# Convolution, feed-forward, attention and top-two mixture-of-experts layers in float32

A Trainium2 kernel in raw Bass, and a series of changes to it. Each change is traced through the code, then its result is given.

The sync engine streams weight blocks into six `raw` slots; the scalar engine copies each after the 48 of `w_ada` into `whi`, the vector or GpSimd engine puts the remainder in `wlo`, and the tensor engine forms each product from three matmuls on these halves. The last part routes tokens to eight experts in `round_of(r)`, with up to three more rounds for experts that hold more than 128 tokens. A round has 42 blocks and seven chunks: `gate(c)` and `up(c)` fill PSUM banks, Silu writes `sg`, a multiply writes `am`, `turn(c)` transposes `am` into `ps[6]`, and `down(c)` accumulates in `ps[4]` and `ps[5]`. Semaphores carry the chunk from engine to engine: `e_silu`, `e_a`, `e_t`, `e_hi` and `e_lo` each rise once per chunk, while `used`, `hi_made` and `raw_free` pace the weight blocks. While a round runs, `result_hi` and `result_lo_part` take the previous round's sums out of `ps[4]` and `ps[5]`, and `scatter` and `add_scattered` add them to `macc`.

## The inputs

The reference program's inputs, by name, type and shape:

~~~text
x: float32 [1, 256, 1024]
c: float32 [1, 1024]
ctx: float32 [1, 256, 1024]
c_ctx: float32 [1024]
e_ada_w: float32 [1, 1024, 6144]
e_ada_b: float32 [1, 6144]
e_norm1: float32 [1, 1024]
e_norm2: float32 [1, 1024]
e_w_in: float32 [1, 1024, 2560]
e_hy_short: float32 [1, 3, 2304]
e_hy_w1: float32 [1, 33, 64]
e_hy_b1: float32 [1, 64]
e_hy_freq: float32 [1, 64]
e_hy_w2: float32 [1, 64, 64]
e_hy_b2: float32 [1, 64]
e_hy_w3: float32 [1, 64, 1536]
e_hy_skip: float32 [1, 768]
e_w_out: float32 [1, 1024, 1024]
e_ffn_wg: float32 [1, 1024, 2816]
e_ffn_wu: float32 [1, 1024, 2816]
e_ffn_wd: float32 [1, 2816, 1024]
o_ada_w: float32 [1, 1024, 6144]
o_ada_b: float32 [1, 6144]
o_norm1: float32 [1, 1024]
o_norm2: float32 [1, 1024]
o_w_in: float32 [1, 1024, 2304]
o_q_norm: float32 [1, 64]
o_k_norm: float32 [1, 64]
o_sink: float32 [1, 8]
o_sc_conv: float32 [1, 3, 512]
o_w_out: float32 [1, 1024, 1024]
o_router_w: float32 [1, 1024, 8]
o_router_b: float32 [1, 8]
o_moe_wg: float32 [1, 8, 1024, 3584]
o_moe_wu: float32 [1, 8, 1024, 3584]
o_moe_wd: float32 [1, 8, 3584, 1024]
~~~

## The kernel

This version passes the check below. Parts that the changes do not touch are left out, as marked.

~~~python
from contextlib import ExitStack
import numpy as np
import concourse.bass as bass
from concourse import mybir
F32 = mybir.dt.float32
F32R = mybir.dt.float32r
I32 = mybir.dt.int32
ACT = mybir.ActivationFunctionType
ALU = mybir.AluOpType
AX = mybir.AxisListType
P = 128
D = 1024
KT = D // P
L = 256
T = 2 * L
EPS = 1e-6
HY = 768
HT = HY // P
HALF = HY // 2
FF_PAIRS = 2816 // 256
NEXP = 8
CHUNK = 512
NCH = 3584 // CHUNK
ROUND_BLOCKS = 6 * NCH
OVER = 3
NTAB = NEXP + OVER + 1
RAW = 6
SPLIT = 3
BLK = 2048
POOL_SLOT = 5
ADA_BLOCKS = 48
WIN, WOUT, FFN = 10, 4, 6 * FF_PAIRS
OWIN, OWOUT = 9, 4
J_WIN = 0
J_WOUT = J_WIN + WIN
J_FFN = J_WOUT + WOUT
J_OWIN = J_FFN + FFN
J_OWOUT = J_OWIN + OWIN
J_MOE = J_OWOUT + OWOUT
WIN_TILES = [18, 19] + [s + 2 * i + a for i in range(3) for s in (6, 12, 0) for a in range(2)]
OWIN_TILES = [4, 5, 0, 1, 2, 3] + [6 + s + i for i in range(4) for s in (4, 8, 0)]
VEC = {}
# ... lines 43 to 50 left out
NVEC = _columns()
HEADS = [h for i in range(4) for h in (i, i + 4)]
ROUND = 1.5 * 2 ** 23
TURN = (6.28125, float(2 * np.pi - 6.28125))
def gate_block(c):
    return 6 * c - 2 if c else 0
def down_block(c):
    return 6 * c + 8 if c < NCH - 1 else ROUND_BLOCKS - 2
class Steps:
    def __init__(self, engine, sem):
        self.engine, self.sem, self.n = engine, sem, 0
    def step(self, instruction):
        instruction.then_inc(self.sem, 1)
        self.n += 1
        self.engine.wait_ge(self.sem, self.n)
def block_at(j, turn=0, per=0):
    b = ADA_BLOCKS + j
    uses = b // RAW + 1
    return b % RAW, (uses + turn * (per // RAW) if per else uses)
def build(nc, a, out):
    ctx = ExitStack()
    with ctx:
        def sb(name, shape, dt=F32, where=ctx):
            return where.enter_context(nc.sbuf_tensor(name, shape, dt))
        def sem(name):
            return ctx.enter_context(nc.semaphore(name))
# ... lines 77 to 199 left out
        ps = [ctx.enter_context(nc.psum_tensor(f"ps{i}", [P, 512], F32)) for i in range(8)]
# ... lines 201 to 239 left out
        ut_copy = sem("ut_copy")
        fn_ab = sem("fn_ab")
        fn_abc = sem("fn_abc")
        m_ps = sem("m_ps")
        m_z = sem("m_z")
        m_hi = sem("m_hi")
        m_ready = sem("m_ready")
        x_ps = sem("x_ps")
        x_prod = sem("x_prod")
        x_spec = sem("x_spec")
        skips = sem("skips")
        o_ps = sem("o_ps")
        res_done = sem("res_done")
        ff_silu = sem("ff_silu")
        ff_a = sem("ff_a")
        ff_hi = sem("ff_hi")
        ff_lo = sem("ff_lo")
        ff_d = sem("ff_d")
        ff_added = sem("ff_added")
        q_ps = sem("q_ps")
        q_sq = sem("q_sq")
        q_raw = sem("q_raw")
        q_ms = sem("q_ms")
        q_root = sem("q_root")
        q_n = sem("q_n")
        q_rot = sem("q_rot")
        q_done = sem("q_done")
        v_copy = sem("v_copy")
        v_ps = sem("v_ps")
        v_done = sem("v_done")
        s_gc = sem("s_gc")
        s_hx = sem("s_hx")
        s_y = sem("s_y")
        a_s = sem("a_s")
        a_ctx = sem("a_ctx")
        a_loc = sem("a_loc")
        a_max = sem("a_max")
        a_sink = sem("a_sink")
        a_exp = sem("a_exp")
        a_p = sem("a_p")
        a_t = sem("a_t")
        a_tc = sem("a_tc")
        a_o = sem("a_o")
        r_lg = sem("r_lg")
        r_sub = sem("r_sub")
        r_exp = sem("r_exp")
        r_sel = sem("r_sel")
        r_pos = sem("r_pos")
        r_tab = sem("r_tab")
        t_ps = sem("t_ps")
        t_hi = sem("t_hi")
        t_lo = sem("t_lo")
        misc = sem("misc")
        misc_free = sem("misc_free")
        hot_made = sem("hot_made")
        down_zero = sem("down_zero")
        g_hi = sem("g_hi")
        e_silu = sem("e_silu")
        e_a = sem("e_a")
        e_t = sem("e_t")
        e_hi = sem("e_hi")
        e_lo = sem("e_lo")
        e_yhi = sem("e_yhi")
        e_y = sem("e_y")
        y_done = sem("y_done")
        stored = sem("stored")
        dve_s = sem("dve_s")
        block = ctx.enter_context(nc.Block())
        def oin_free(n):
            if n < 6:
                return (v_copy, 1) if n == 1 else (q_raw, max(n, 1))
            return (s_gc, s_hx, s_y)[(n - 6) % 3], (n - 6) // 3 + 1
        def col(name, i=0, n=1):
            at = VEC[name].start + i
            return vec[:, at:at + n]
        def half(ap):
            return ap.rearrange("p (s t) -> p s t", s=2)
        def split_block(j):
            return whi[:, j % SPLIT, :], wlo[:, j % SPLIT, :]
        @block.sync
        def _(sp):
            def load(slot, uses, src, n=BLK):
                if not (isinstance(uses, int) and uses == 1):
                    sp.wait_ge(raw_free[slot], uses - 1)
                sp.dma_start(raw[:, slot, 0:n], src).then_inc(raw_loaded[slot], 16)
            def at(src, i):
                return src[bass.ds(i, 1)].rearrange("a p n -> p (a n)")
            for s in range(RAW):
                load(s, 1, a["w_ada"][s])
            with sp.Fori(1, ADA_BLOCKS // RAW) as r:
                for s in range(RAW):
                    load(s, r + 1, at(a["w_ada"], r * RAW + s))
            for j in range(WIN):
                load(*block_at(J_WIN + j), a["w_in"][j])
            for j in range(WOUT):
                load(*block_at(J_WOUT + j), a["w_out"][j])
            with sp.Fori(0, FF_PAIRS) as r:
                for s in range(6):
                    load(*block_at(J_FFN + s, r, 6), at(a["w_ffn"], r * 6 + s), BLK // 2)
            for j in range(OWIN):
                load(*block_at(J_OWIN + j), a["w_oin"][j])
            for j in range(OWOUT):
                load(*block_at(J_OWOUT + j), a["w_oout"][j])
            def round_of(r, expert):
                for i in range(ROUND_BLOCKS):
                    load(*block_at(J_MOE + i, r, ROUND_BLOCKS), at(a["w_moe"], expert * ROUND_BLOCKS + i))
            with sp.Fori(0, NEXP) as r:
                round_of(r, r)
            sp.wait_ge(r_tab, 1)
            crowded = sp.value_load(infoi[0:1, 0:1], min_val=0, max_val=OVER)
            with sp.Fori(NEXP, NEXP + OVER) as r:
# ... lines 351 to 356 left out
        def _(pe):
            mm = nc.tensor.matmul
            def wait_block(j, turn=0, per=0):
                slot, uses = block_at(j, turn, per)
                pe.wait_ge(raw_free[slot], uses)
            def three(dst, w, x, start, stop):
                mm(dst, w[0], x[0], start=start, stop=False)
                mm(dst, w[0], x[1], start=False, stop=False)
                return mm(dst, w[1], x[0], start=False, stop=stop)
            def hidden(k, n):
                return hhi[:, k, 0:n], hlo[:, k, 0:n]
            def weights(j, at):
                return whi[:, j % SPLIT, at:at + P], wlo[:, j % SPLIT, at:at + P]
# ... lines 370 to 419 left out
            def norm_mean(n, s, width):
                pe.wait_ge(n_sum, 7 * n + 7)
                if n == 0:
                    pe.wait_ge(f_il1, 1)
                mm(ps[6][:, 0:width], mean[:], s[:, 0:width], start=True, stop=True).then_inc(n_mean, 1)
            norm_mean(0, ssum0, T)
            modulation(4, 8, 3, 4)
            def transpose_u(c):
                pe.wait_ge(u_made, c + 1)
                if c >= 2:
                    pe.wait_ge(ut_copy, c - 1)
                for s in range(4):
                    m = nc.tensor.transpose(ps[4 + c % 2][:, s * P:(s + 1) * P], u[:, c, s * P:(s + 1) * P], ident[:])
                m.then_inc(ut_ps, 1)
# ... lines 434 to 555 left out
            def qk_rotate(y):
                pe.wait_ge(q_n, y + 1)
                if y == 2:
                    pe.wait_ge(q_done, 1)
                mm(ps[6 + y % 2][:], rot[:], qn[:, y], start=True, stop=True).then_inc(q_rot, 1)
            def transpose_v():
                pe.wait_ge(v_copy, 1)
                for s in range(4):
                    m = nc.tensor.transpose(ps[5][:, s * P:(s + 1) * P], vt[:, s * P:(s + 1) * P], ident[:])
                m.then_inc(v_ps, 1)
# ... lines 566 to 629 left out
            for t in range(2):
                for k in range(KT):
                    m = mm(ps[6][:, t * NEXP:(t + 1) * NEXP], ht[:, k, t * P:(t + 1) * P], rw[:, k, :],
                           start=(k == 0), stop=(k == KT - 1))
            m.then_inc(r_lg, 1)
            for t in range(2):
                for h in range(2):
                    for i in range(4):
                        m = nc.tensor.transpose(ps[2 * t + h][:, i * P:(i + 1) * P],
                                                ht[:, 4 * h + i, t * P:(t + 1) * P], ident[:])
                    m.then_inc(t_ps, 1)
            pe.wait_ge(r_sel, 1)
            mm(ps[7][:, 0:8], tri[:, 0], sel[:, 0], start=True, stop=True)
            mm(ps[7][:, 8:16], tri[:, 1], sel[:, 0], start=True, stop=False)
            mm(ps[7][:, 8:16], tri[:, 0], sel[:, 1], start=False, stop=True)
            mm(ps[7][:, 16:24], tri[:, 1], sel[:, 0], start=True, stop=False)
            mm(ps[7][:, 16:24], tri[:, 1], sel[:, 1], start=False, stop=True).then_inc(r_pos, 1)
            def gather(h, made):
                pe.wait_ge(hot_made, made)
                for kk in range(4):
                    k = 4 * h + kk
                    for i in range(4):
                        src = hklo if i % 2 else hkhi
                        m = mm(ps[7][:, kk * P:(kk + 1) * P], src[:, i // 2, k * P:(k + 1) * P], hot[:, i // 2],
                               start=(i == 0), stop=(i == 3))
                m.then_inc(misc, 1)
            def scatter(q):
                for kk in range(2):
                    k = 2 * q + kk
                    mm(ps[7][:, kk * L:(kk + 1) * L], yhi[:, k * P:(k + 1) * P], hott[:], start=True, stop=False)
                    m = mm(ps[7][:, kk * L:(kk + 1) * L], ylo[:, k * P:(k + 1) * P], hott[:], start=False, stop=True)
                m.then_inc(misc, 1)
            pe.wait_ge(t_lo, 4)
            gather(0, 1)
            pe.wait_ge(misc_free, 1)
            gather(1, 1)
            def round_of(r):
                def block_wait(i):
                    wait_block(J_MOE + i, r, ROUND_BLOCKS)
                    return J_MOE + i
                def rhs(j, at):
                    return whi[:, j % SPLIT, at:at + CHUNK], wlo[:, j % SPLIT, at:at + CHUNK]
                def chunk_in(c, first, bank):
                    for h in range(2):
                        j = block_wait(first + h)
                        for kk in range(4):
                            k = 4 * h + kk
                            w = rhs(j, kk * CHUNK)
                            mm(ps[bank][:], ghi[:, k], w[0], start=(k == 0), stop=False)
                            mm(ps[bank][:], ghi[:, k], w[1], start=False, stop=False)
                            m = mm(ps[bank][:], glo[:, k], w[0], start=False, stop=(k == KT - 1))
                        m.then_inc(used, 1)
                def gate(c):
                    if c == 0:
                        pe.wait_ge(misc_free, 7 * r + 2)
                    pe.wait_ge(e_a, NCH * r + max(c - 1, 0))
                    chunk_in(c, gate_block(c), c % 2)
                def up(c):
                    chunk_in(c, gate_block(c) + 2, 2 + c % 2)
                def turn(c):
                    pe.wait_ge(e_a, NCH * r + c + 1)
                    pe.wait_ge(e_lo, NCH * r + c)
                    for i in range(4):
                        m = nc.tensor.transpose(ps[6][:, i * P:(i + 1) * P], am[:, i * P:(i + 1) * P], ident[:])
                    m.then_inc(e_t, 1)
                def down(c):
                    pe.wait_ge(e_lo, NCH * r + c + 1)
                    if c == 0:
                        pe.wait_ge(e_y, r + 1)
                    for h in range(2):
                        j = block_wait(down_block(c) + h)
                        for i in range(4):
                            f, n = 2 * h + i // 2, i % 2
                            w = rhs(j, (i // 2) * D + n * CHUNK)
                            mm(ps[4 + n][:], athi[:, f], w[0], start=(c == 0 and f == 0), stop=False)
                            mm(ps[4 + n][:], athi[:, f], w[1], start=False, stop=False)
                            m = mm(ps[4 + n][:], atlo[:, f], w[0], start=False, stop=(c == NCH - 1 and f == 3))
                        m.then_inc(used, 1)
                def spare(i):
                    pe.wait_ge(misc_free, 2 + 7 * r + i)
                for c in range(NCH):
                    gate(c)
                    if c:
                        turn(c - 1)
                    up(c)
                    if c == NCH - 1:
                        spare(5)
                        gather(0, r + 2)
                    if c:
                        down(c - 1)
                    if c == 0:
                        pe.wait_ge(e_y, r + 1)
                    if c < 4:
                        spare(c)
                        scatter(c)
                    if c == 4:
                        spare(4)
                        for t in range(2):
                            nc.tensor.transpose(ps[7][:, t * P:(t + 1) * P], hot[:, t].bitcast(F32), ident[:])
                        for t in range(2):
                            m = mm(ps[7][:, 256:257], hot[:, t].bitcast(F32), cw[:, t:t + 1],
                                   start=(t == 0), stop=(t == 1))
                        m.then_inc(misc, 1)
                turn(NCH - 1)
                spare(6)
                gather(1, r + 2)
                down(NCH - 1)
            with pe.Fori(0, NEXP) as r:
                round_of(r)
            crowded = pe.value_load(infoi[0:1, 0:1], min_val=0, max_val=OVER)
            with pe.Fori(NEXP, NEXP + OVER) as r:
                with pe.If(r < crowded + NEXP):
                    round_of(r)
            pe.wait_ge(e_y, crowded + (NEXP + 1))
            for q in range(4):
                pe.wait_ge(misc_free, crowded * 7 + (2 + 7 * NEXP + q))
                scatter(q)
        @block.scalar
        def _(act):
            def copy(dst, src, scale=1.0):
                return nc.scalar.activation(dst, src, ACT.Copy, scale=scale)
            def split(j, turn=0, per=0, n=BLK):
                slot, uses = block_at(j, turn, per)
                act.wait_ge(raw_loaded[slot], uses * 16)
                if per or j >= SPLIT:
                    act.wait_ge(used, turn * per + (j - SPLIT + 1) if per else j - SPLIT + 1)
                copy(whi[:, j % SPLIT, 0:n], raw[:, slot, 0:n]).then_inc(hi_made, 1)
            done = [0]
            def until(j_end):
                while done[0] < j_end:
                    j = done[0]
                    split(j, n=BLK // 2 if J_FFN <= j < J_OWIN else BLK)
                    done[0] += 1
# ... lines 763 to 781 left out
            def norm_act(n, src, ready, sqb, rs, width, h_free, full=None):
                for d in range(KT):
                    act.wait_ge(*ready(d))
                    if d >= 2:
                        act.wait_ge(n_sum, 7 * n + max(1, d - 2))
                    nc.scalar.activation(sqb[:, d % 2, 0:width], src[:, d, 0:width], ACT.Square).then_inc(n_sq, 1)
                act.wait_ge(n_mean, n + 1)
# ... lines 789 to 807 left out
                def copy_u(c):
                    act.wait_ge(ut_ps, c + 1)
                    copy(utok[:, :, c * P:(c + 1) * P],
                         ps[4 + c % 2][:].rearrange("p (s c) -> p s c", s=4)).then_inc(ut_copy, 1)
# ... lines 812 to 834 left out
            def silu(turn):
                for q in range(2):
                    act.wait_ge(ff_lo, turn)
                    nc.scalar.activation(sil[:, q], ps[q][:], ACT.Silu).then_inc(ff_silu, 1)
            def split_a(turn):
                for q in range(2):
                    act.wait_ge(ff_a, turn + q + 1)
                    copy(ahi[:, q], sil[:, q]).then_inc(ff_hi, 1)
# ... lines 843 to 858 left out
            def qk_root(y):
                act.wait_ge(q_ms, y + 1)
                act.wait_ge(q_n, y) if y else None
                nc.scalar.activation(rr[:], ps[4 + y % 2][:], ACT.Sqrt, bias=eps[:]).then_inc(q_root, 1)
# ... lines 863 to 872 left out
                elif n < 6:
                    y, at = n // 2, (n % 2) * L
                    nc.scalar.activation(qsq[:, y, at:at + L], src[:, 0:L], ACT.Square).then_inc(q_sq, 1)
                    copy(qraw[:, y, at:at + L], src[:, 0:L]).then_inc(q_raw, 1)
                elif (n - 6) % 3 == 0:
                    if n > 6:
                        act.wait_ge(s_hx, (n - 6) // 3)
                    copy(gcs[:], src[:, 0:L]).then_inc(s_gc, 1)
                if n == 4:
                    qk_root(0)
                if n == 7:
                    qk_root(1)
                if n == 9:
                    qk_root(2)
            act.wait_ge(used, J_OWOUT)
            act.wait_ge(s_y, 4)
            copy(hhi[:, 4:8, 0:L], ysc[:]).then_inc(m_hi, 1)
            for b in range(2):
                for x in range(8):
                    g = 8 * b + x
                    act.wait_ge(a_s, g + 1)
                    copy(sc[:, x, L:T], ps[x % 4][:, L:T], 0.125).then_inc(a_ctx, 1)
                act.wait_ge(a_max, b + 1)
                nc.scalar.activation(esink[:], esink[:], ACT.Exp).then_inc(a_sink, 1)
                for x in range(8):
                    nc.scalar.activation(sc[:, x], sc[:, x], ACT.Exp, bias=nmax[:, x:x + 1],
                                         accum_out=ssm[:, x:x + 1]).then_inc(a_exp, 1)
                for x in range(8):
                    g = 8 * b + x
                    act.wait_ge(a_t, g + 1)
                    if g >= 2:
                        act.wait_ge(a_o, g - 1)
                    copy(pt[:, x % 2], ps[4 + x % 2][:].rearrange("p (s c) -> p s c", s=4)).then_inc(a_tc, 1)
                act.wait_ge(a_o, 8 * b + 8)
                copy(hhi[:, 0:4, b * P:(b + 1) * P],
                     ps[6 + b][:].rearrange("p (k c) -> p k c", k=4)).then_inc(m_hi, 1)
            for j in range(OWOUT):
                act.wait_ge(used, J_OWOUT + j + 1)
                until(min(J_OWOUT + j + 4, J_MOE))
            norm_act(3, res, lambda d: (res_done, 16 + d + 1), sq, rstd, L, J_MOE, full=ht)
            act.wait_ge(r_sub, 1)
            nc.scalar.activation(ex[:], ex[:], ACT.Exp).then_inc(r_exp, 1)
            for i in range(4):
                act.wait_ge(t_ps, i + 1)
                copy(hkhi[:, i // 2, (i % 2) * 512:(i % 2) * 512 + 512], ps[i][:]).then_inc(t_hi, 1)
            def split_gathered(h, count, gathered):
                act.wait_ge(misc, count)
                copy(ghi[:, 4 * h:4 * h + 4, :], ps[7][:].rearrange("p (k c) -> p k c", k=4)).then_inc(g_hi, 1)
            split_gathered(0, 1, 0)
            split_gathered(1, 2, 0)
            def result_hi():
                for n in range(2):
                    nc.scalar.activation(yhi[:, n * CHUNK:(n + 1) * CHUNK], ps[4 + n][:], ACT.Identity,
                                         scale=wslot[:]).then_inc(e_yhi, 1)
            act.wait_ge(zeroed, 4)
            act.wait_ge(down_zero, 1)
            def round_of(r):
                def chunk_hi(c):
                    act.wait_ge(e_t, NCH * r + c + 1)
                    copy(athi[:], ps[6][:].rearrange("p (k c) -> p k c", k=4)).then_inc(e_hi, 1)
                for x in range(ROUND_BLOCKS):
                    if x == 3:
                        act.wait_ge(used, r * ROUND_BLOCKS + J_MOE)
                        act.wait_ge(misc_free, 7 * r + 2)
                        result_hi()
                    for c in range(NCH):
                        if x == gate_block(c) + 4:
                            act.wait_ge(used, r * ROUND_BLOCKS + (J_MOE + gate_block(c) + 2))
                            act.wait_ge(e_a, NCH * r + c)
                            nc.scalar.activation(sg[:], ps[c % 2][:], ACT.Silu).then_inc(e_silu, 1)
                        if c < NCH - 1 and x == down_block(c):
                            chunk_hi(c)
                    if x == 30:
                        act.wait_ge(misc, 7 * r + 7)
                        copy(hott[:], ps[7][:, 0:L])
                        copy(wslot[:], ps[7][:, L:L + 1]).then_inc(misc_free, 1)
                    if x == 40:
                        split_gathered(0, 7 * r + 8, r)
                    split(J_MOE + x, r, ROUND_BLOCKS)
                chunk_hi(NCH - 1)
                split_gathered(1, 7 * r + 9, r)
            with act.Fori(0, NEXP) as r:
                round_of(r)
            crowded = act.value_load(infoi[0:1, 0:1], min_val=0, max_val=OVER)
            with act.Fori(NEXP, NEXP + OVER) as r:
                with act.If(r < crowded + NEXP):
                    round_of(r)
            act.wait_ge(used, crowded * ROUND_BLOCKS + (NEXP * ROUND_BLOCKS + J_MOE))
            result_hi()
        @block.vector
        def _(dve):
            vv = nc.vector
            own = Steps(dve, dve_s)
            def split(j, turn=0, per=0, n=BLK):
                slot, uses = block_at(j, turn, per)
                if slot == POOL_SLOT:
                    return
                dve.wait_ge(hi_made, turn * per + (j + 1) if per else j + 1)
                vv.tensor_tensor(wlo[:, j % SPLIT, 0:n], raw[:, slot, 0:n], whi[:, j % SPLIT, 0:n].bitcast(F32),
                                 ALU.subtract).then_inc(raw_free[slot], 1)
            done = [0]
            def until(j_end):
                while done[0] < j_end:
                    j = done[0]
                    split(j, n=BLK // 2 if J_FFN <= j < J_OWIN else BLK)
                    done[0] += 1
            dve.wait_ge(c_even, 48)
            for i in range(2):
                dve.wait_ge(f_ps, i + 1)
                if i:
                    dve.wait_ge(f_sin, 1)
                own.step(vv.tensor_scalar(sarg[:], ps[i][0:64, 0:L], col("b1" if i == 0 else "b2")[0:64],
                                          col("freq")[0:64], ALU.add, ALU.mult))
                own.step(vv.tensor_scalar(rstd0[0:64, 0:L], sarg[:], float(1 / (2 * np.pi)), ROUND, ALU.mult, ALU.add))
                own.step(vv.tensor_scalar(rstd0[0:64, 0:L], rstd0[0:64, 0:L], ROUND, None, ALU.subtract))
                for part in TURN:
                    own.step(vv.scalar_tensor_tensor(out=sarg[:], in0=rstd0[0:64, 0:L], scalar=-part, in1=sarg[:],
                                                     op0=ALU.mult, op1=ALU.add))
                vv.tensor_scalar(sarg[:], sarg[:], 3.1415925, -3.1415925, ALU.min, ALU.max).then_inc(f_arg, 1)
            dve.wait_ge(c_filt, 16 * 6)
            for h in range(2):
                dve.wait_ge(f_ps, 3 + h)
                if h:
                    dve.wait_ge(f_l1, 1)
# ... lines 997 to 1020 left out
                def lo(d):
                    dve.wait_ge(n_hi, 8 * n + d + 1)
                    h = sqb[:, d % 2, 0:width] if full is None else full[:, d, :]
                    vv.tensor_tensor(hlo[:, d, 0:width], h, hhi[:, d, 0:width].bitcast(F32),
                                     ALU.subtract).then_inc(n_ready, 1)
# ... lines 1026 to 1073 left out
            def result(i):
                dve.wait_ge(m_ps, i + 3)
                dve.wait_ge(skips, i + 1)
                own.step(vv.scalar_tensor_tensor(out=u[:, i], in0=ps[4 + i % 2][:], scalar=il1[:, i:i + 1],
                                                 in1=u[:, i], op0=ALU.mult, op1=ALU.add))
                vv.tensor_tensor(x0c[:, i], u[:, i], x0c[:, i], ALU.mult).then_inc(m_z, 1)
            def result_lo(i):
                dve.wait_ge(m_hi, 3 + i)
                vv.tensor_tensor(hlo[:, i], x0c[:, i], hhi[:, i].bitcast(F32), ALU.subtract).then_inc(m_ready, 1)
# ... lines 1083 to 1139 left out
            def qk_norm(y):
                dve.wait_ge(q_root, y + 1)
                own.step(vv.reciprocal(rr[:], rr[:]))
                dve.wait_ge(q_raw, 1 + 2 * y)
                vv.scalar_tensor_tensor(out=qn[:, y], in0=qraw[:, y], scalar=col("q_norm" if y else "k_norm"),
                                        in1=rr[:], op0=ALU.mult, op1=ALU.mult).then_inc(q_n, 1)
# ... lines 1146 to 1165 left out
            def pad_v():
                dve.wait_ge(v_ps, 1)
                dve.wait_ge(zeroed, 2)
                v = ps[5][:].rearrange("p (s c) -> p s c", s=4)
                vv.tensor_copy(vpad[:, :, 0, 0:64], v[:, :, 0:64])
                vv.tensor_copy(vpad[:, :, 1, 64:128], v[:, :, 64:128]).then_inc(v_done, 1)
# ... lines 1172 to 1176 left out
                if n >= 6 and kind == 1:
                    dve.wait_ge(s_gc, i + 1)
                    vv.tensor_tensor(gm[:], gcs[:], ps[n % 4][:, 0:L], ALU.mult).then_inc(s_hx, 1)
                    dve.wait_ge(s_hx, i + 1)
                    own.step(vv.tensor_scalar(gcv[:], gm[:], col("sc", 4 + i), None, ALU.mult))
                    own.step(vv.scalar_tensor_tensor(out=gcv[:, 1:L], in0=gm[:, 0:L - 1], scalar=col("sc", i),
                                                     in1=gcv[:, 1:L], op0=ALU.mult, op1=ALU.add))
                    own.step(vv.scalar_tensor_tensor(out=gcv[:, 0:L - 1], in0=gm[:, 1:L], scalar=col("sc", 8 + i),
                                                     in1=gcv[:, 0:L - 1], op0=ALU.mult, op1=ALU.add))
                if n >= 6 and kind == 2:
                    vv.tensor_tensor(ysc[:, i], ps[n % 4][:, 0:L], gcv[:], ALU.mult).then_inc(s_y, 1)
                    dve.wait_ge(s_y, i + 1)
                if n == 4:
                    pad_v()
                    qk_norm(0)
                if n == 7:
                    qk_turn(0)
                    qk_norm(1)
                if n == 9:
                    qk_norm(2)
                if n == 10:
                    qk_turn(1)
                if n == 12:
                    qk_turn(2)
            dve.wait_ge(m_hi, 9)
            vv.tensor_tensor(hlo[:, 4:8, 0:L], ysc[:], hhi[:, 4:8, 0:L].bitcast(F32), ALU.subtract).then_inc(m_ready, 1)
            dve.wait_ge(c_mask, 16)
            for b in range(2):
                for x in range(8):
                    g = 8 * b + x
                    dve.wait_ge(a_ctx, g + 1)
                    vv.scalar_tensor_tensor(out=sc[:, x, 0:L], in0=ps[x % 4][:, 0:L], scalar=0.125, in1=mask[:, b],
                                            op0=ALU.mult, op1=ALU.add).then_inc(a_loc, 1)
                dve.wait_ge(a_ctx, 8 * b + 8)
                dve.wait_ge(a_loc, 8 * b + 8)
                own.step(vv.tensor_reduce(smax[:], sc[:], AX.X, ALU.max))
                own.step(vv.tensor_tensor(smax[:], smax[:], col("sink", 0, 8), ALU.max))
                vv.tensor_tensor(esink[:], col("sink", 0, 8), smax[:], ALU.subtract)
                vv.tensor_scalar(nmax[:], smax[:], -1.0, None, ALU.mult).then_inc(a_max, 1)
                dve.wait_ge(a_exp, 8 * b + 8)
                own.step(vv.tensor_tensor(sden[:], ssm[:], esink[:], ALU.add))
                own.step(vv.reciprocal(sden[:], sden[:]))
                for x in range(8):
                    vv.tensor_scalar(sc[:, x], sc[:, x], sden[:, x:x + 1], None, ALU.mult).then_inc(a_p, 1)
                dve.wait_ge(m_hi, 10 + b)
                vv.tensor_tensor(hlo[:, 0:4, b * P:(b + 1) * P], ps[6 + b][:].rearrange("p (k c) -> p k c", k=4),
                                 hhi[:, 0:4, b * P:(b + 1) * P].bitcast(F32), ALU.subtract).then_inc(m_ready, 1)
            for n in range(KT):
                residual(n, J_OWOUT + n // 2, 8, omod, L, min(J_OWOUT + n // 2 + 3, J_MOE))
            norm_dve(3, res, sq, rstd, L, omod, 24, full=ht)
            def by_expert(x):
                return x.unsqueeze(2).to_broadcast([P, 2, NEXP, NEXP])
            def by_token(x):
                return x.unsqueeze(2).to_broadcast([P, 2, NEXP])
            dve.wait_ge(c_moe, 64)
            for n in range(2):
                m = vv.memset(ps[4 + n][:], 0.0)
            m.then_inc(down_zero, 1)
            dve.wait_ge(r_lg, 1)
            own.step(vv.tensor_tensor(lg[:], ps[6][:, 0:16].rearrange("p (t e) -> p t e", t=2),
                                      col("router_b", 0, 8).unsqueeze(1).to_broadcast([P, 2, NEXP]), ALU.add))
            own.step(vv.tensor_reduce(top[:], lg[:], AX.X, ALU.max))
            vv.tensor_tensor(ex[:], lg[:], by_token(top[:]), ALU.subtract).then_inc(r_sub, 1)
            mine = lg[:].unsqueeze(3).to_broadcast([P, 2, NEXP, NEXP])
            vv.tensor_tensor(gt[:], by_expert(lg[:]), mine, ALU.is_gt)
            own.step(vv.tensor_tensor(eq[:], by_expert(lg[:]), mine, ALU.is_equal))
            own.step(vv.tensor_tensor(eq[:], eq[:], low[:].unsqueeze(1).to_broadcast([P, 2, NEXP, NEXP]), ALU.mult))
            own.step(vv.tensor_tensor(gt[:], gt[:], eq[:], ALU.add))
            own.step(vv.tensor_reduce(rank[:], gt[:], AX.X, ALU.add))
            vv.tensor_scalar(sel[:], rank[:], 2.0, None, ALU.is_lt).then_inc(r_sel, 1)
            dve.wait_ge(r_sel, 1)
            dve.wait_ge(r_exp, 1)
            own.step(vv.tensor_tensor(ex[:], ex[:], sel[:], ALU.mult))
            own.step(vv.tensor_reduce(den[:], ex[:], AX.X, ALU.add))
            own.step(vv.reciprocal(den[:], den[:]))
            own.step(vv.tensor_tensor(ctab[:, :, 0:NEXP], ex[:], by_token(den[:]), ALU.mult))
            dve.wait_ge(r_pos, 1)
            slot = ptab[:, :, 0:NEXP]
            own.step(vv.scalar_tensor_tensor(out=slot, in0=ps[7][:, 0:16].rearrange("p (t e) -> p t e", t=2),
                                             scalar=1.0, in1=sel[:], op0=ALU.add, op1=ALU.mult))
            own.step(vv.tensor_scalar(slot, slot, 1.0, None, ALU.subtract))
            own.step(vv.tensor_scalar(ov[:], ps[7][:, 16:24], float(P), None, ALU.is_gt))
            ovb = ov[:].unsqueeze(1).to_broadcast([P, NEXP, NEXP])
            own.step(vv.tensor_tensor(gt[:, 0], low[:], ovb, ALU.mult))
            own.step(vv.tensor_reduce(ovr[:], gt[:, 0], AX.X, ALU.add))
            for i in range(OVER):
                own.step(vv.scalar_tensor_tensor(out=osel[:], in0=ovr[:], scalar=float(i), in1=ov[:],
                                                 op0=ALU.is_equal, op1=ALU.mult))
                both = osel[:].unsqueeze(1).to_broadcast([P, 2, NEXP])
                own.step(vv.scalar_tensor_tensor(out=obc[:], in0=slot, scalar=float(1 - P), in1=both,
                                                 op0=ALU.add, op1=ALU.mult))
                own.step(vv.tensor_reduce(ptab[:, :, NEXP + i], obc[:], AX.X, ALU.add))
                own.step(vv.tensor_scalar(ptab[:, :, NEXP + i:NEXP + i + 1], ptab[:, :, NEXP + i:NEXP + i + 1],
                                          1.0, None, ALU.subtract))
                own.step(vv.tensor_tensor(obc[:], ctab[:, :, 0:NEXP], both, ALU.mult))
                own.step(vv.tensor_reduce(ctab[:, :, NEXP + i], obc[:], AX.X, ALU.add))
                own.step(vv.tensor_tensor(obc[:, 0], osel[:], enum[:], ALU.mult))
                own.step(vv.tensor_reduce(info[:, 1 + i:2 + i], obc[:, 0], AX.X, ALU.add))
            own.step(vv.memset(ptab[:, :, NTAB - 1:NTAB], -1.0))
            own.step(vv.memset(ctab[:, :, NTAB - 1:NTAB], 0.0))
            own.step(vv.tensor_reduce(info[:, 0:1], ov[:], AX.X, ALU.add))
            vv.tensor_copy(infoi[:], info[:]).then_inc(r_tab, 1)
            def one_hot(turn):
                vv.tensor_copy(cw[:].unsqueeze(2), ctab[:, :, bass.ds(turn, 1)])
                for t in range(2):
                    m = vv.tensor_scalar(hot[:, t], iota[:], ptab[:, t, bass.ds(turn, 1)], None, ALU.is_equal)
                m.then_inc(hot_made, 1)
            dve.wait_ge(c_iota, 16)
            one_hot(0)
            for i in range(4):
                at = slice((i % 2) * 512, (i % 2) * 512 + 512)
                dve.wait_ge(t_hi, i + 1)
                vv.tensor_tensor(hklo[:, i // 2, at], ps[i][:], hkhi[:, i // 2, at].bitcast(F32),
                                 ALU.subtract).then_inc(t_lo, 1)
            def gathered_lo(h, count):
                dve.wait_ge(g_hi, count)
                k = slice(4 * h, 4 * h + 4)
                vv.tensor_tensor(glo[:, k, :], ps[7][:].rearrange("p (k c) -> p k c", k=4), ghi[:, k, :].bitcast(F32),
                                 ALU.subtract).then_inc(misc_free, 1)
# ... lines 1296 to 1298 left out
            def result_lo_part(count):
                for n in range(2):
                    dve.wait_ge(e_yhi, count - 1 + n)
                    m = vv.scalar_tensor_tensor(out=ylo[:, n * CHUNK:(n + 1) * CHUNK], in0=ps[4 + n][:], scalar=wslot[:],
                                                in1=yhi[:, n * CHUNK:(n + 1) * CHUNK].bitcast(F32),
                                                op0=ALU.mult, op1=ALU.subtract)
                m.then_inc(e_y, 1)
            def add_scattered(q, count):
                dve.wait_ge(misc, count)
                vv.tensor_tensor(macc[:, 2 * q:2 * q + 2, :], macc[:, 2 * q:2 * q + 2, :], half(ps[7][:]),
                                 ALU.add).then_inc(misc_free, 1)
            def round_of(r):
                def chunk_lo(c):
                    dve.wait_ge(e_hi, NCH * r + c + 1)
                    vv.tensor_tensor(atlo[:], ps[6][:].rearrange("p (k c) -> p k c", k=4), athi[:].bitcast(F32),
                                     ALU.subtract).then_inc(e_lo, 1)
                for x in range(ROUND_BLOCKS):
                    if x == 3:
                        result_lo_part(2 * r + 2)
                    for c in range(NCH):
                        if x == gate_block(c) + 6:
                            dve.wait_ge(used, r * ROUND_BLOCKS + (J_MOE + gate_block(c) + 4))
                            dve.wait_ge(e_silu, NCH * r + c + 1)
                            vv.tensor_tensor(am[:], sg[:], ps[2 + c % 2][:], ALU.mult).then_inc(e_a, 1)
                        if c < NCH - 1 and x == down_block(c):
                            chunk_lo(c)
                    if x in (6, 12, 18, 24):
                        q = x // 6 - 1
                        add_scattered(q, 7 * r + (3 + q))
                    if x == 31:
                        dve.wait_ge(misc, 7 * r + 7)
                        one_hot(r + 1)
                    if x == 40:
                        gathered_lo(0, 2 * r + 3)
                    split(J_MOE + x, r, ROUND_BLOCKS)
                chunk_lo(NCH - 1)
                gathered_lo(1, 2 * r + 4)
            with dve.Fori(0, NEXP) as r:
# ... lines 1337 to 1351 left out
            def split(j, turn=0, per=0, n=BLK):
                slot, uses = block_at(j, turn, per)
                if slot != POOL_SLOT:
                    return
                pool.wait_ge(hi_made, turn * per + (j + 1) if per else j + 1)
                gp.tensor_tensor(wlo[:, j % SPLIT, 0:n], raw[:, slot, 0:n], whi[:, j % SPLIT, 0:n].bitcast(F32),
                                 ALU.subtract).then_inc(raw_free[slot], 1)
            done = [0]
            def until(j_end):
                while done[0] < j_end:
                    j = done[0]
                    split(j, n=BLK // 2 if J_FFN <= j < J_OWIN else BLK)
                    done[0] += 1
# ... lines 1365 to 1417 left out
            def round_of(r):
                for x in range(ROUND_BLOCKS):
                    split(J_MOE + x, r, ROUND_BLOCKS)
# ... lines 1421 to 1481 left out
def column_tiles(w):
    n = w.shape[1] // 256
    return w.reshape(KT, P, n, 256).transpose(2, 1, 0, 3).reshape(n, P, BLK)
def by_tiles(w, order, axis):
    tiles = np.split(w, w.shape[axis] // P, axis)
    return np.concatenate([tiles[i] for i in order], axis)
def vectors(x):
    v = np.zeros((P, NVEC), np.float32)
    def put(name, a):
        v[:a.shape[0], VEC[name]] = a
    def cols(a):
        return a.reshape(-1, P).T
# ... lines 1494 to 1507 left out
def layout(x):
# ... lines 1509 to 1531 left out
    a["w_oout"] = column_tiles(np.concatenate([heads[h] for h in HEADS] + [w[512:]], 0))
    gate, up = (x[n][0].reshape(NEXP, 2, 4, P, NCH, CHUNK).transpose(4, 0, 1, 3, 2, 5)
                for n in ("o_moe_wg", "o_moe_wu"))
    down = x["o_moe_wd"][0].reshape(NEXP, NCH, 2, 2, P, D).transpose(1, 0, 2, 4, 3, 5)
    moe = np.empty((NEXP, ROUND_BLOCKS, P, BLK), np.float32)
    for c in range(NCH):
        g = gate_block(c)
        moe[:, g:g + 2] = gate[c].reshape(NEXP, 2, P, BLK)
# ... lines 1540 to 1545 left out
def kernel(**inputs):
# ... lines 1547 to 1550 left out
    a = {n: nc.dram_tensor(n, v.shape, F32, kind="ExternalInput").ap() for n, v in arrays.items()}
    out = nc.dram_tensor("out", (D, L), F32, kind="ExternalOutput").ap()
# ... lines 1553 to 1556 left out
~~~

## The check

Each version is built for the chip and then run in the instruction-level simulator with its race detector on. The run must end, and the outputs must be finite and agree with the reference within bounds. A version can fail by a data race (a PSUM bank conflict among them), a semaphore race, a deadlock, NaN or inf, wrong values, a read of memory that it has not written, or a refusal by the build. The simulator fills memory that was never written with NaN and refuses most reads of bytes that still belong to an earlier tile.

## Change 1, to the kernel above

~~~diff
--- before.py
+++ after.py
@@ -687,8 +687,8 @@
                 def up(c):
                     chunk_in(c, gate_block(c) + 2, 2 + c % 2)
                 def turn(c):
-                    pe.wait_ge(e_a, NCH * r + c + 1)
-                    pe.wait_ge(e_lo, NCH * r + c)
+                    pe.wait_ge(e_a, NCH * r + (c + 2))
+                    pe.wait_ge(e_lo, NCH * r + (c + 1))
                     for i in range(4):
                         m = nc.tensor.transpose(ps[6][:, i * P:(i + 1) * P], am[:, i * P:(i + 1) * P], ident[:])
                     m.then_inc(e_t, 1)
~~~

The change raises both counts that `turn(c)` awaits on the tensor engine by one, to `NCH * r + (c + 2)` on `e_a` and `NCH * r + (c + 1)` on `e_lo`. Two things are to be checked: whether `e_a` can reach its new count before `up(c + 1)` is issued, and whether `e_lo` can reach its new count before the transposes of `turn(c)` increment `e_t`.

In `round_of` the tensor engine issues `gate(1)`, then `turn(0)`, then `up(1)`. In round 0 `turn(0)` now asks for `e_a` at 2. The vector engine adds one to `e_a` per multiply into `am`: chunk 0 at `x == 6`, chunk 1 at `x == gate_block(1) + 6`, which is 10. The chunk 1 multiply first waits for `used` at `J_MOE + 8`, and blocks 6 and 7 of the round belong to `up(1)`, behind `turn(0)`. So `e_a` stays at 1.

The vector engine does not even reach `x == 10`. At `x == 8` its `chunk_lo(0)` waits for `e_hi` at 1. The scalar engine, at its own `x == 8`, is in `chunk_hi(0)`, waiting for `e_t` at 1, which only the last transpose of `turn(0)` gives. Tensor waits for vector, vector for scalar, scalar for tensor.

The `e_lo` count is a second fault: `turn(0)` asks for 1, which `chunk_lo(0)` supplies only after these same transposes. The `e_a` wait stands one line earlier and is met first.

Verdict: it deadlocks.

Result: the version deadlocked.

~~~text
DeadlockException: Deadlock detected!
simulate(): machine quiescent with 8 timeline(s) still parked — deadlock:
  Core 0: ACT waits for PE, PE waits for DVE, DVE waits for ACT.
  The program has branches, so an instruction said to be still to come may never run.
  Core 0: ACT is stuck at I-6113 (Activation, kernel.py:750): e_t (Sem208) is 0 and must be >= 1. PE I-4052 (Matmult, kernel.py:693) would add 1, but comes 4 instructions after I-4047, where PE is stuck; 13 more instructions would add to it.
  Core 0: PE is stuck at I-4047 (RegisterAlu, just before kernel.py:693): e_a (Sem207) is 1 and must be >= 2. DVE I-7731 (TensorTensor, kernel.py:1322) adds 1 on each pass of its loop, and DVE is stuck in that loop at I-7745; 13 more instructions would add to it.
[cut]
~~~

## Change 2, to the kernel above

~~~diff
--- before.py
+++ after.py
@@ -292,7 +292,6 @@
         misc = sem("misc")
         misc_free = sem("misc_free")
         hot_made = sem("hot_made")
-        down_zero = sem("down_zero")
         g_hi = sem("g_hi")
         e_silu = sem("e_silu")
         e_a = sem("e_a")
@@ -682,18 +681,18 @@
                 def gate(c):
                     if c == 0:
                         pe.wait_ge(misc_free, 7 * r + 2)
-                    pe.wait_ge(e_a, NCH * r + max(c - 1, 0))
+                    pe.wait_ge(e_a, NCH * r + (max(c - 1, 0) + 1))
                     chunk_in(c, gate_block(c), c % 2)
                 def up(c):
                     chunk_in(c, gate_block(c) + 2, 2 + c % 2)
                 def turn(c):
-                    pe.wait_ge(e_a, NCH * r + c + 1)
-                    pe.wait_ge(e_lo, NCH * r + c)
+                    pe.wait_ge(e_a, NCH * r + (c + 2))
+                    pe.wait_ge(e_lo, NCH * r + (c + 1))
                     for i in range(4):
                         m = nc.tensor.transpose(ps[6][:, i * P:(i + 1) * P], am[:, i * P:(i + 1) * P], ident[:])
                     m.then_inc(e_t, 1)
                 def down(c):
-                    pe.wait_ge(e_lo, NCH * r + c + 1)
+                    pe.wait_ge(e_lo, NCH * r + (c + 2))
                     if c == 0:
                         pe.wait_ge(e_y, r + 1)
                     for h in range(2):
@@ -925,7 +924,8 @@
                     nc.scalar.activation(yhi[:, n * CHUNK:(n + 1) * CHUNK], ps[4 + n][:], ACT.Identity,
                                          scale=wslot[:]).then_inc(e_yhi, 1)
             act.wait_ge(zeroed, 4)
-            act.wait_ge(down_zero, 1)
+            act.wait_ge(e_a, 1)
+            act.wait_ge(e_lo, 1)
             def round_of(r):
                 def chunk_hi(c):
                     act.wait_ge(e_t, NCH * r + c + 1)
@@ -1229,9 +1229,8 @@
             def by_token(x):
                 return x.unsqueeze(2).to_broadcast([P, 2, NEXP])
             dve.wait_ge(c_moe, 64)
-            for n in range(2):
-                m = vv.memset(ps[4 + n][:], 0.0)
-            m.then_inc(down_zero, 1)
+            vv.memset(ps[4][:], 0.0).then_inc(e_a, 1)
+            vv.memset(ps[5][:], 0.0).then_inc(e_lo, 1)
             dve.wait_ge(r_lg, 1)
             own.step(vv.tensor_tensor(lg[:], ps[6][:, 0:16].rearrange("p (t e) -> p t e", t=2),
                                       col("router_b", 0, 8).unsqueeze(1).to_broadcast([P, 2, NEXP]), ALU.add))
~~~

The change removes `down_zero`, lets the memsets of `ps[4]` and `ps[5]` increment `e_a` and `e_lo`, and raises the tensor engine's waits on both by one. Two things are to be checked: whether each Silu write of `sg` follows the multiply reading its previous contents, with `act.wait_ge(e_a, NCH * r + c)` unchanged, and whether both memsets finish before `result_hi` first reads those banks.

For `c >= 1` the Silu stands at `x == gate_block(c) + 4`, which is `6c + 2`, and `chunk_hi(c - 1)` stands at the same `x`, one pass earlier in the loop over `c`. That `chunk_hi` waits for `e_t` at `7r + c`, given by `turn(c - 1)`, which waited for `e_a` at `7r + c + 1`: one memset and `7r + c` multiplies. The multiply of chunk `c - 1` has therefore read `sg`. Chunk 0 of a later round follows `chunk_hi(6)`, whose `turn(6)` waited for `7r + 1`. The weaker `e_a` wait decides nothing.

Before `round_of` the scalar engine waits for both `e_a` and `e_lo` at 1. A multiply needs `e_silu` and `chunk_lo` needs `e_hi`, both raised inside that `round_of`, so these first counts come from the memsets. The Trainium skill's page "PSUM — Partial Sum Buffer" states that an increment attached to an engine instruction fires on completion, so both banks are zero before `result_hi`. The waits in `gate`, `turn` and `down` each rise by exactly that one count.

Verdict: it passes the check.

Result: the version passed the check.

## Change 3, on top of change 2

~~~diff
--- before.py
+++ after.py
@@ -938,7 +938,7 @@
                     for c in range(NCH):
                         if x == gate_block(c) + 4:
                             act.wait_ge(used, r * ROUND_BLOCKS + (J_MOE + gate_block(c) + 2))
-                            act.wait_ge(e_a, NCH * r + c)
+                            act.wait_ge(e_a, NCH * r + (c + 1))
                             nc.scalar.activation(sg[:], ps[c % 2][:], ACT.Silu).then_inc(e_silu, 1)
                         if c < NCH - 1 and x == down_block(c):
                             chunk_hi(c)
~~~

The change raises by one the `e_a` count that the scalar engine awaits before writing `sg` with Silu. Two things are to be checked: whether `e_a` can reach `NCH * r + (c + 1)` without needing chunk `c`'s own Silu, and whether that count, including the memset's increment, places the write after the multiply into `am` that reads the previous chunk's `sg`.

The count `7r + c + 1` is one memset plus `7r + c` multiplies, the last being that of chunk `c - 1`, or of chunk 6 a round earlier when `c` is 0. That multiply waits for `e_silu` at `7r + c`, which the Silu of the preceding chunk gives. For `c >= 1` the scalar engine has also just passed `chunk_hi(c - 1)` at the same `x`, `6c + 2`. Its `e_t` came from `turn(c - 1)`, which waited for `e_a` at `7r + (c + 1)`. For `c == 0` the count is 1 in round 0, already awaited before `round_of`; later it is `7r + 1`, already awaited by the previous `turn(6)`. The wait is met on arrival.

The memset is the first count, since no multiply can run before the scalar engine's `act.wait_ge(e_a, 1)` lets a Silu raise `e_silu`. The multiply of chunk `c` cannot stand in for an earlier one, as it needs `e_silu` at `7r + c + 1` from the Silu about to be issued. So `7r + c + 1` includes the multiply that read the previous `sg`, and the new write follows it.

Verdict: it passes the check.

Result: the version passed the check.

## Change 4, to the kernel above

~~~diff
--- before.py
+++ after.py
@@ -693,7 +693,7 @@
                         m = nc.tensor.transpose(ps[6][:, i * P:(i + 1) * P], am[:, i * P:(i + 1) * P], ident[:])
                     m.then_inc(e_t, 1)
                 def down(c):
-                    pe.wait_ge(e_lo, NCH * r + c + 1)
+                    pe.wait_ge(e_lo, NCH * r + (c + 2))
                     if c == 0:
                         pe.wait_ge(e_y, r + 1)
                     for h in range(2):
~~~

The change raises by one the `e_lo` count that `down(c)` awaits before its matmuls on `athi` and `atlo`. Two things are to be checked: whether `e_lo` can reach `NCH * r + (c + 2)` before the tensor engine issues `turn(c + 1)`, and whether the count awaited by `down(NCH - 1)` can be reached without work from a later round.

On the tensor engine `down(0)` follows `up(1)` and precedes `gate(2)` and `turn(1)`. In round 0 it now asks for `e_lo` at 2. `chunk_lo(0)` gives 1; the second count is `chunk_lo(1)`, at `x == 14` on the vector engine. That needs `chunk_hi(1)`, which needs `e_t` at 2 from `turn(1)`, still behind `down(0)`.

The block stream closes the circle sooner. `J_MOE` is 93, and the tensor engine has used blocks 0 to 7 of the round, so `used` is 101. The scalar engine's split of block 11, `j` 104, waits for `used` at `104 - 3 + 1`, which is 102, a count that `down(0)` would add after block 8. The vector engine's split of block 11 waits for `hi_made` at 105, which that scalar split would give, and so never reaches `x == 14`. Tensor waits for vector, vector for scalar, scalar for tensor.

`down(NCH - 1)` is a second fault: it asks for `7r + 8`, while the round ends at `7r + 7`. `down(0)` of round 0 is met first.

Verdict: it deadlocks.

Result: the version deadlocked.

~~~text
DeadlockException: Deadlock detected!
simulate(): machine quiescent with 8 timeline(s) still parked — deadlock:
  Core 0: DVE waits for ACT, ACT waits for PE, PE waits for DVE.
  The program has branches, so an instruction said to be still to come may never run.
  Core 0: DVE is stuck at I-7762 (TensorTensor, kernel.py:971): hi_made (Sem112) is 104 and must be >= 105. ACT I-6061 (Activation, kernel.py:750) adds 1 on each pass of its loop, and ACT is stuck in that loop at I-6140; 83 more instructions would add to it.
  Core 0: ACT is stuck at I-6140 (Activation, kernel.py:750): used (Sem113) is 101 and must be >= 102. PE I-3968 (Matmult, kernel.py:680) adds 1 on each pass of its loop, and PE is stuck in that loop at I-4081; 83 more instructions would add to it.
[cut]
~~~

## Change 5, on top of change 2

~~~diff
--- before.py
+++ after.py
@@ -292,6 +292,7 @@
         misc = sem("misc")
         misc_free = sem("misc_free")
         hot_made = sem("hot_made")
+        down_zero = sem("down_zero")
         g_hi = sem("g_hi")
         e_silu = sem("e_silu")
         e_a = sem("e_a")
@@ -681,7 +682,7 @@
                 def gate(c):
                     if c == 0:
                         pe.wait_ge(misc_free, 7 * r + 2)
-                    pe.wait_ge(e_a, NCH * r + (max(c - 1, 0) + 1))
+                    pe.wait_ge(e_a, NCH * r + max(c - 1, 0))
                     chunk_in(c, gate_block(c), c % 2)
                 def up(c):
                     chunk_in(c, gate_block(c) + 2, 2 + c % 2)
@@ -1229,8 +1230,9 @@
             def by_token(x):
                 return x.unsqueeze(2).to_broadcast([P, 2, NEXP])
             dve.wait_ge(c_moe, 64)
-            vv.memset(ps[4][:], 0.0).then_inc(e_a, 1)
-            vv.memset(ps[5][:], 0.0).then_inc(e_lo, 1)
+            for n in range(2):
+                m = vv.memset(ps[4 + n][:], 0.0)
+            m.then_inc(down_zero, 1)
             dve.wait_ge(r_lg, 1)
             own.step(vv.tensor_tensor(lg[:], ps[6][:, 0:16].rearrange("p (t e) -> p t e", t=2),
                                       col("router_b", 0, 8).unsqueeze(1).to_broadcast([P, 2, NEXP]), ALU.add))
~~~

The change restores `down_zero` as the semaphore that the memsets increment and lowers `gate`'s `e_a` wait by one, leaving the other waits on `e_a` and `e_lo` as they were. Two things are to be checked: whether the scalar engine's waits for `e_a` and `e_lo` at 1 can be met before its `round_of` starts, and whether the counts in `turn` and `down` match the increments that remain.

The scalar engine keeps `act.wait_ge(e_a, 1)` and `act.wait_ge(e_lo, 1)` in front of its `round_of`, while the memsets now raise `down_zero`. The first count of `e_a` must then come from the multiply into `am` at `x == 6`, which waits for `e_silu` at 1, raised by a Silu inside the scalar engine's `round_of`.

The vector engine stops even earlier. `until` ends at `J_MOE`, so `hi_made` is 93, and the split at `x == 0` waits for 94, which the scalar engine's `split(J_MOE + x, r, ROUND_BLOCKS)` would give inside that same `round_of`. Scalar waits for vector, vector for scalar. On the tensor engine `gate(0)` passes its `e_a` wait at 0, then waits in `wait_block` for `J_MOE`: slot 141 % 6 is 3, use 24, and `raw_free[3]` is raised by that vector split.

`turn` and `down` are a second fault. `turn(0)` asks for `e_a` at 2 before `up(1)` can feed the second multiply, and `down(0)` for `e_lo` at 2 before `turn(1)`. Neither is reached.

Verdict: it deadlocks.

Result: the version deadlocked.

~~~text
DeadlockException: Deadlock detected!
simulate(): machine quiescent with 42 timeline(s) still parked — deadlock:
  core 0 I-3957: parked on DeviceAcquire { device: Engine { engine: PE, component: WAIT_STAGE }, role: OTHER, parts: DeviceParts { mask: 65535, mode: 0 } }
  core 0 I-3957: parked on SemWait { wait: SyncWait { sync_type: semaphore, id: 109, ant_name: Some("raw_free3"), wait_mode: sem_ge_reg, wait_value: None, wait_reg: Some("PE_tmp_3954") }, receive_overhead_ns: 29 }
  core 0 I-3958: parked on DeviceAcquire { device: Engine { engine: PE, component: WAIT_STAGE }, role: OTHER, parts: DeviceParts { mask: 65535, mode: 0 } }
  core 0 I-3959: parked on DeviceAcquire { device: Engine { engine: PE, component: WAIT_STAGE }, role: OTHER, parts: DeviceParts { mask: 65535, mode: 0 } }
[cut]
~~~
